# A change to a kernel

A Trainium2 kernel in raw Bass. Each change is traced through the code before it is run; then its result is given, and at the end why.

## The inputs

From the reference program:

~~~python
D_MODEL = 1024
BATCH = 1
SEQ = 512
DEPTH = 1
N_META = 16
BLOCK_Q = 128
EPS = 1e-6
NEG_INF = -1e30
SSM_WIDTH = D_MODEL // 2
SSM_GROUP = 16
SSM_GROUPS = SSM_WIDTH // SSM_GROUP
SSM_STATE = 64
DT_MIN = 1e-3
DT_MAX = 1e-1
ATT_HEADS = 4
QK_DIM = 64
V_DIM = 2 * QK_DIM
ATT_WIDTH = ATT_HEADS * V_DIM
QK_COLS = ATT_HEADS * 2 * QK_DIM
IN_COLS = SSM_WIDTH + 2 * QK_COLS + ATT_WIDTH + 2 * D_MODEL
SPLITS = (SSM_WIDTH,
          SSM_WIDTH + QK_COLS,
          SSM_WIDTH + 2 * QK_COLS,
          SSM_WIDTH + 2 * QK_COLS + ATT_WIDTH,
          SSM_WIDTH + 2 * QK_COLS + ATT_WIDTH + D_MODEL)
D_FF = ((8 * D_MODEL // 3 + 127) // 128) * 128
CONV_W = 3
DEPTH_2 = 2
GLA_HEADS = 4
GLA_DK = D_MODEL // 2 // GLA_HEADS
GLA_DV = D_MODEL // GLA_HEADS
GLA_GATE_RANK = 16
GLA_TAU = 16.0
GLA_CHUNK = 64
NSA_HEADS = 16
NSA_GROUPS = 4
NSA_HPG = NSA_HEADS // NSA_GROUPS
NSA_HEAD_DIM = D_MODEL // NSA_HEADS
CMP_BLOCK = 32
CMP_STRIDE = 16
CMP_HIDDEN = 256
SLC_BLOCK = 64
def setup_inputs(seed=0):
    out = dict(first_inputs(seed))
    for name, value in second_inputs(seed + 1).items():
        if name != "x":
            out[name + "_2"] = value
    return out
def setup_inputs(seed=0):
    import zlib
    import numpy as np
    out = dict(_drawn_inputs(seed))
    spreads = {}
    factors = {'ssm_a_re': 200.0,
     'ssm_glu_b': 8.0,
     'conv_b': 3.193,
     'gla_norm_g_2': 3.464,
     'nsa_cmp_pe_2': 3.792,
     'ssm_a_im': 10.739,
     'ssm_log_dt': 2.73,
     'ssm_b_re': 11.721,
     'ssm_b_im': 19.061,
     'ssm_c_re': 11.363,
     'ssm_c_im': 14.065}
    for name, (base, spread) in spreads.items():
        noise = np.random.default_rng([zlib.crc32(name.encode()), seed]).standard_normal(out[name].shape)
        drawn = base * np.exp(spread * noise) if base else spread * noise
        out[name] = __import__('jax').numpy.asarray(drawn.astype(out[name].dtype))
    for name, factor in factors.items():
        out[name] = (out[name] * factor).astype(out[name].dtype)
    return out
~~~

## The kernel

This version passes the check below. Parts that the changes do not touch are left out, as marked.

~~~python
from contextlib import ExitStack, contextmanager
import itertools
import math
import numpy as np
import concourse.bass as bass
from concourse import mybir
F32 = mybir.dt.float32
I32 = mybir.dt.int32
U32 = mybir.dt.uint32
F32R = mybir.dt.float32r
BF16 = mybir.dt.bfloat16
ALU = mybir.AluOpType
ACT = mybir.ActivationFunctionType
AX = mybir.AxisListType
P = 128
D = 1024
KD = D // P
SEQ = 512
META = 16
T1 = SEQ + META
HALF = T1 // 2
TT = SEQ // P
# ... lines 23 to 32 left out
GH = 4
NH = 16
NG = 4
NCMP = 31
NE = 16
# ... lines 38 to 40 left out
NB = SEQ // P + NGRP - 1
# ... lines 42 to 46 left out
NX = SEQ // P - 1
SPLITS = 5
def constants():
# ... lines 50 to 66 left out
    pos = np.arange(SEQ).reshape(TT, P)
# ... lines 68 to 71 left out
    s["restart"] = np.broadcast_to((np.arange(SEQ) % 64 != 0).astype(np.float32), (P, SEQ))
# ... lines 73 to 83 left out
    s["cos"], s["sin"] = rope(np.arange(SEQ))
# ... lines 85 to 94 left out
    thr = [[[128.0 * k if g2 < g else 1e9 for k in range(1, SEQ // P)] for g2 in range(NGRP)] for g in range(NGRP)]
# ... lines 96 to 121 left out
        self.place, self.before, self.last, self.n_ring = [], [], [None] * RING, 0
# ... lines 123 to 191 left out
class Router:
    def __init__(self, K, tag, layer, xT, bank):
        self.K, self.nc, self.ps, self.xT, self.bank, self.base = K, K.nc, K.ps, xT, bank, K.n_normed
# ... lines 195 to 204 left out
        self.hi_done, self.lo_done = K.sems(tag, "hi_done", "lo_done")
        self.loaded, self.padded, self.turned, self.evac, self.evac_v, self.part_done, self.part_out, self.lg_done, self.rh_done, self.rl_done = K.sems(
            tag, "loaded", "padded", "turned", "evac", "evac_v", "part_done", "part_out", "lg_done", "rh_done", "rl_done")
    def keep_warm(self, n, bank, c0=0):
# ... lines 209 to 231 left out
    def load(self, pool):
        self.nc.gpsimd.memset(self.wr[:, :, NE:32], 0.0).then_inc(self.padded, 1)
        pool.dma_start(self.wr[:, :, 0:NE], self.K.A["moe_w_router_2"].rearrange("(k p) e -> p k e", p=P)).then_inc(self.loaded, 16)
        pool.dma_start(self.pick[:], self.K.const(2, "pick")).then_inc(self.loaded, 16)
# ... lines 236 to 246 left out
    def partial(self, pe, u):
        if u == 0:
            pe.wait_ge(self.loaded, 32)
# ... lines 250 to 283 left out
    def scalar_end(self, act, junk, centred):
# ... lines 285 to 291 left out
        self.K.square_root(act, 0, junk, centred)
        self.K.square_root(act, 1, junk, centred)
        self.round_x(act, 0)
        self.K.square_root(act, 2, junk, centred)
# ... lines 296 to 298 left out
        self.K.square_root(act, 3, junk, centred)
# ... lines 300 to 314 left out
def dense(x):
    return x[:].rearrange("p k c -> p (k c)")[:, 0:KD * SEQ].rearrange("p (k c) -> p k c", k=KD)
# ... lines 317 to 328 left out
class Program:
    def __init__(self, nc, A, places1, places2, root):
        self.nc, self.A, self.p1, self.p2, self.root, self.stage_sems = nc, A, places1, places2, root, []
        self.offset = {}
        self.ps = root.enter_context(nc.psum_tensor("ps", [P, 8, 512], F32))
# ... lines 334 to 342 left out
        self.W = Weights(self.ring, self.sems("slab_landed", *range(RING + EXTRA)), self.sem("slab_used"))
# ... lines 344 to 363 left out
    def sems(self, tag, *names):
        return [self.sem(f"{tag}_{x}") for x in names]
# ... lines 366 to 411 left out
        A = self.A
# ... lines 413 to 461 left out
    def norm_stage(self, tag, gam, bet, dstT=None, dstT_lo=None, to_dram=None):
        nc, ps, W, h, st = self.nc, self.ps, self.W, self.h, self.lst
        with self.new_stage() as ctx:
            normed, turned, evac, lo_out, own = self.sems(tag, "normed", "turned", "evac", "lo_out", "own")
# ... lines 466 to 507 left out
    def residual(self, link, t, new, centred, scale=ALPHA):
        st, y = self.lst, self.h[:, t, :].rearrange("p (a c) -> p a c", a=2)
        link(self.nc.vector.scalar_tensor_tensor(y, y, scale, new, ALU.mult, ALU.add, accum_out=st[:, 3, t:t + 1]))
        self.nc.vector.tensor_scalar(st[:, 4, t:t + 1], st[:, 3, t:t + 1], -1 / D, None, ALU.mult).then_inc(centred, 1)
    def squares(self, act, junk, centred):
        for t in range(TT):
            act.wait_ge(centred, t + 1)
# ... lines 515 to 526 left out
    def square_root(self, act, t, junk, centred):
        lst = self.lst
        act.wait_ge(centred, t + 1)
# ... lines 530 to 535 left out
    def norm_tile(self, dve, link, t, tmp, gam, bet, centred):
        x, lst = self.h[:, t, :], self.lst
        dve.wait_ge(centred, t + 1)
# ... lines 539 to 569 left out
    def front_stage(self, m):
        nc, ps, W, A, h = self.nc, self.ps, self.W, self.A, self.h
        with self.new_stage() as ctx:
# ... lines 573 to 605 left out
            x_in, u_in, t_in, y_stored = (self.sems("fr_" + n, *range(c)) for n, c in (("x_in", 6), ("u_in", 4), ("t_in", 4), ("y_stored", 4)))
            (a_in, c_in, b_in, g_in, m_in, lam_in, zeroed, start, a_turned, sin_in, sin_out, padded, c_turned, c_out, rs, normed, turned, evac, low,
             lam_sum, lam_exp, proj_out, v_read, vt_built, vt_done, vt_out, r_built, k_done, k_out, x_done, x_out, x_read,
             s_out, y_done, y_out, sq_done, r_done, q_out, u_stored, k_stored, own, actown) = self.sems(
                "fr", "a_in", "c_in", "b_in", "g_in", "m_in", "lam_in", "zeroed", "start", "a_turned", "sin_in", "sin_out", "padded", "c_turned",
# ... lines 611 to 620 left out
            a_loads = [(an[:, 0], A["ssm_a_re"].rearrange("o (j g) p -> (o j) (g p)", g=2)),
                       (an[:, 1], A["ssm_a_im"].rearrange("o (j g) p -> (o j) (g p)", g=2)),
                       (ldt, A["ssm_log_dt"][0].partition_broadcast(P))]
# ... lines 624 to 629 left out
            lam_loads = [(lam4[:, i, :], A[n][0].partition_broadcast(P)) for i, n in enumerate(("lam_q1", "lam_k1", "lam_q2", "lam_k2"))]
# ... lines 631 to 773 left out
            def _(act):
                for to, frm in a_loads:
                    act.dma_start(to, frm).then_inc(a_in, 16)
                act.preload_act_table_set("natural_log_exp_and_others")
                act.wait_ge(zeroed, 4)
# ... lines 779 to 798 left out
                for what, i in moves:
# ... lines 800 to 846 left out
                    elif what == "k":
                        act.wait_ge(k_done, i + 1)
                        if i == 0:
                            act.wait_ge(zeroed, 4)
# ... lines 851 to 863 left out
            def _(pool):
                nc.gpsimd.memset(eps, EPS).then_inc(zeroed, 1)
                nc.gpsimd.memset(st[:, 0, :], 0.0).then_inc(zeroed, 1)
                nc.gpsimd.memset(Kp[:], 0.0).then_inc(zeroed, 1)
                nc.gpsimd.memset(bpad[:], 0.0).then_inc(zeroed, 1)
                for t in range(TT):
                    pool.wait_ge(x_in[1 + t], 16)
                for to, frm in b_loads:
                    pool.dma_start(to, frm).then_inc(b_in, 16)
                for to, frm in lam_loads:
                    pool.dma_start(to, frm).then_inc(lam_in, 16)
                for to, frm in m_loads:
                    pool.dma_start(to, frm).then_inc(m_in, 16)
# ... lines 877 to 918 left out
            def _(dve):
# ... lines 920 to 1023 left out
                dve.wait_ge(zeroed, 4)
# ... lines 1025 to 1135 left out
            def _(sp):
                for n, (to, frm) in enumerate(x_loads):
                    sp.dma_start(to, frm).then_inc(x_in[n], 16)
                for to, frm in c_loads:
                    sp.dma_start(to, frm).then_inc(c_in, 16)
                sp.dma_start(g1, A["norm1_g"][0].partition_broadcast(P)).then_inc(g_in, 16)
                W.send(sp)
    def attend_stage(self, m):
        nc, ps, W = self.nc, self.ps, self.W
# ... lines 1145 to 1153 left out
        with self.new_stage() as ctx:
# ... lines 1155 to 1160 left out
            m_done, s_done, s_read, maxed, exped, w_done, t_done, t_out, o_done, o_out, own = self.sems(
# ... lines 1162 to 1166 left out
            def _(pe):
                def attention(it):
# ... lines 1169 to 1187 left out
                    if 0 <= u < N:
# ... lines 1189 to 1193 left out
                        for b in range(i + 1):
                            n, c0 = KT[b]
                            to = ps[0:n, 2, 0:nq] if b == 0 else ps[:, 3, P * (b - 1):P * (b - 1) + nq]
                            ins = nc.tensor.transpose(to, w[0:nq, u % 2, c0:c0 + n], self.ident[0:nq, 0:nq])
# ... lines 1198 to 1304 left out
            def _(pool):
# ... lines 1306 to 1309 left out
                for to, frm in m["mx_loads"]:
                    pool.dma_start(to, frm).then_inc(m["mx_loaded"], 16)
# ... lines 1312 to 1317 left out
    def mix_stage(self, m):
        nc, ps, W, A, h = self.nc, self.ps, self.W, self.A, self.h
        with self.new_stage() as ctx:
# ... lines 1321 to 1326 left out
            mean128, gb, sub, loads, loaded = m["mean128"], m["gb"], m["sub"], m["mx_loads"], m["mx_loaded"]
            eps = sb(ctx, "mx_eps", [P, 1])
            sq = h[:].rearrange("p t d -> p (t d)")[:, 0:H1 * T1].rearrange("p (a c) -> p a c", a=H1)
            (start, sq_done, r_done, at_done, at_hi, at_lo, y_hi, y_lo, ys_done, ys_hi, ys_lo, mx_hi, m_out, u_out,
             dve_out, gated, x_in, own, actown) = self.sems(
# ... lines 1332 to 1339 left out
            xs0, xs1 = self.over("fd_xs0", [P, 2, SEQ], "n2_g"), self.over("fd_xs1", [P, 2, 2, SEQ], "uT", (FFN_LINE - self.offset["uT"]) % LINE)
            xh0 = self.over("fd_xh0", [P, 2, SEQ], "mx_yl", 2 * T1 * 4 + (FFN_LINE - self.offset["mx_yl"] - 2 * T1 * 4) % LINE)
# ... lines 1342 to 1344 left out
            def glu(i, n=1):
                y, i = (gT, i) if i < 16 else (g_more, i - 16)
                return y[:, i:i + n, 0:SEQ]
            (loaded2, h_added, rs, normed, turned, xt_hi, xt_lo, o_read, a_done, a_out, b_done, c_done, ge_done, g_done, f_hi, f_lo,
             xs_hi, xs_lo, dn_read, y_done, y_added, x_turned, x_hi, x_lo, o_done) = self.sems(
                "ff", "loaded", "h_added", "rs", "normed", "turned", "xt_hi", "xt_lo", "o_read", "a_done", "a_out", "b_done", "c_done",
                "ge_done", "g_done", "f_hi", "f_lo", "xs_hi", "xs_lo", "dn_read", "y_done", "y_added", "x_turned", "x_hi", "x_lo", "o_done")
            loads2 = [(g2[:], A["norm2_g"][0].partition_broadcast(P))]
# ... lines 1353 to 1376 left out
            def _(pe):
# ... lines 1378 to 1384 left out
                pe.wait_ge(loaded, 16 * len(loads))
# ... lines 1386 to 1495 left out
            def _(act):
# ... lines 1497 to 1503 left out
                act.wait_ge(loaded, 16 * len(loads))
                for i in range(4):
# ... lines 1506 to 1508 left out
                    nc.scalar.activation(sg[:, i % 2].rearrange("p (a c) -> p a c", a=2), pair(at["u", i]), ACT.Sigmoid,
                                         bias=gb[:, i:i + 1]).then_inc(u_out, 1)
# ... lines 1511 to 1586 left out
            def _(pool):
# ... lines 1588 to 1592 left out
                for to, frm in loads2:
                    pool.dma_start(to, frm).then_inc(loaded2, 16)
            @block.vector
            def _(dve):
# ... lines 1597 to 1606 left out
                dve.wait_ge(loaded, 16 * len(loads))
# ... lines 1608 to 1673 left out
                for it in range(FT + 1):
                    if it:
                        F.lo(dve, it + 2)
                    if it < FT:
# ... lines 1678 to 1681 left out
                        link(V.tensor_scalar(c_[:, s], a[:, 2:2 + SEQ], cw[:, 0, it:it + 1], cw[:, 3, it:it + 1], ALU.mult, ALU.add))
                        link(V.scalar_tensor_tensor(c_[:, s], a[:, 3:3 + SEQ], cw[:, 1, it:it + 1], c_[:, s], ALU.mult, ALU.add))
                        V.scalar_tensor_tensor(c_[:, s], a[:, 4:4 + SEQ], cw[:, 2, it:it + 1], c_[:, s], ALU.mult, ALU.add).then_inc(c_done, 1)
# ... lines 1685 to 1707 left out
    def first_block(self, x):
        A, sb = self.A, self.sb
        with ExitStack() as at:
            flat = self.h[:].rearrange("p t d -> p (t d)")
            m = {"hT": x[0], "hlo": x[1], "uT": sb(at, "uT", [P, 4, T1]), "mlam": sb(at, "mlam", [P, 1]),
                 "v": flat[:, 0:2560].rearrange("p (b c) -> p b c", b=TT + 1),
                 "oT": flat[:, 2560:2560 + H1 * T1].rearrange("p (a c) -> p a c", a=H1), "qkT": self.sb_line(at, "qkT", [P, 8, T1], FFN_LINE)}
            ws = self.sb_line(at, "mx_ws", [P, 2, 2, 2048], FFN_LINE)
            hi_done, lo_done, m["proj_done"], m["gate_done"], m["gate_out"], m["pr_done"], m["mx_done"], m["mx_lo"], m["y_in"], m["mx_loaded"], m["alibi_in"] = self.sems(
                "mx", "hi_done", "lo_done", "proj_done", "gate_done", "gate_out", "pr_done", "mx_done", "mx_lo", "y_in", "loaded", "alibi_in")
            f = {z[0:2]: c for c, z in enumerate(FRONT)}
            turn = {z: c for c, z in enumerate(mix_turns())}
            read = [(m["proj_done"], f["p", 2 * i + 1] + 1) for i in range(6)] + [(m["proj_done"], f["t", 5 * j + 4] + 1) for j in range(2)]
            read += [(m["gate_done"], 4 * q + 4) for q in range(8)] + [(m["pr_done"], turn["u", 3] + 1)]
            read += [(m["pr_done"], turn[z, i] + 1) for z in "sa" for i in (3, 7)]
            homes, free_by = Split.in_turn(ws, 21, read)
            m["alibi"] = sb(at, "xs_alibi", [P, T1])
            m["ws"], m["read"] = ws, read
            with ExitStack() as fr:
                m["S"] = Split(self.W, self.nc, homes, self.n_in + self.n_glu + self.n_so + self.n_ao + self.n_o, [2048] * 25,
                               hi_done, lo_done, free_by)
                self.front_stage(m)
            m["gT"] = sb(at, "gT", [P, 16, T1])
            m["mean128"], m["gb"], m["sub"] = sb(at, "mean128", [P, P]), sb(at, "mx_gb", [P, 4]), sb(at, "mx_sub", [P, 1])
            m["mx_loads"] = [(m["mean128"][:], self.const(1, "mean128")),
                             (m["gb"][:], A["ssm_glu_b"].rearrange("o (t p) -> p (o t)", p=P)),
                             (m["sub"][:], A["subln_g"].rearrange("o p -> p o"))]
            m["spare"] = self.over("ws_qkT", [P, 2, 2048], "qkT")[:]
            wide = self.over("ws_gT", [P, 2, 4224], "gT")
            homes += [ws[:, 1], m["spare"]] + [wide[:, i, 0:4096].rearrange("p (y c) -> p y c", y=2) for i in (1, 0)]
            free_by += [read[19], None, (m["mx_done"], KD), (m["mx_lo"], KD)]
            self.attend_stage(m)
            self.mix_stage(m)
    def gla_project(self, m):
        nc, ps, W, A, h = self.nc, self.ps, self.W, self.A, self.h
        with self.new_stage() as ctx:
# ... lines 1744 to 1750 stand in the diff
            X, e = m["xT"][:, 0:GH], m["xT"][:, GH:2 * GH]
            junk, tmp = nc.alloc_sbuf_tensor_at("gl_junk", [P, D], F32, offset=154176)[:], h[:, TT, :]
            zeros = rT[:, 0:4]
            mn = m["o"][:, 0:GH]
            spare = h[:, TT, :]
            Sm, mask, mean, rr = spare[:, 0:128].rearrange("p (a c) -> p a c", a=2), spare[:, 128:192], spare[:, 192:320], spare[:, 320:832]
            state = kt[:, 0:2].rearrange("p a (b c) -> p (a b) c", c=256)
            gn = sb(ctx, "gl_gn", [P, 2])
            eps = sb(ctx, "gl_eps", [P, 1])
            ws = self.sb_line(ctx, "gp_ws", [P, 2, 2, 2048], 0)
            sq = kt[:, 2:4]
            loaded, start, qk_done, qk_out, low_done, low_out, z_done, z_out, e_done, cs_done, eb_done, dd_done, et_done, \
                v_read, v_done, v_out, r_done, r_out, hi_done, lo_done, e_free, own, actown, kt_done, kt_out, s_done, s_out, kv_done, st_done, \
                o_done, o_out, sq_done, sq_sum, mean_done, mean_out, rs, o_ready, oh_done, ol_done, go_read, y_done, y_out = self.sems(
                    "gp", "loaded", "start", "qk_done", "qk_out", "low_done", "low_out", "z_done", "z_out", "e_done",
# ... lines 1766 to 1772 stand in the diff
                                           + [(v_done, TT)] + [(r_done, 2 * i + 2) for i in range(4)] + [(go_read, i + 1) for i in range(3)])
            S = Split(W, nc, homes, self.n_glow + self.n_gqk + self.n_gv + self.n_gr + self.n_go, [KD * 16] + [2048] * 16, hi_done, lo_done,
                      free_by)
            bank = (5, 6, 7, 0, 1, 2, 3, 4)
            units = [(hd, p) for hd in range(GH) for p in range(4)]
            N = len(units)
            turns = range(-2, N + 3)
# ... lines 1780 to 1786 stand in the diff
            block = ctx.enter_context(nc.Block())
            def rows(n):
                return slice(64 * (n % 2), 64 * (n % 2) + 64)
            def head_of(it):
                return (it - 6) // 4 if 6 <= it <= N + 2 and (it - 6) % 4 == 0 else None
# ... lines 1792 to 1801 stand in the diff
                        pe.wait_ge(z_out, i - 3)
                    self.fm_product3(w, (i % 2) * P, x, ps[:, bank[i], :], qk_done)
                self.tm_product3(pe, S, 5, 4, x, v_read, v_done, lambda t: pe.wait_ge(qk_out, (5, 7, 8, 8)[t]))
                def groups(it):
                    if it < 0:
                        pe.wait_ge(e_free, 1)
                        pe.wait_ge(v_out, it + 4)
                        for hd in (2 * it + 4, 2 * it + 5):
                            for t in range(TT):
                                ins = nc.tensor.transpose(ps[:, 2 + hd, P * t:P * t + P], kt[:, hd, t * P:(t + 1) * P], self.ident[:])
                            ins.then_inc(kt_done, 1)
                        yield
                    if 0 <= it < N:
                        hd, p = units[it]
                        if it == 0:
                            pe.wait_ge(kt_out, GH)
                        else:
                            pe.wait_ge(s_out, it)
                        for n in (2 * p, 2 * p + 1):
                            c = slice(64 * n, 64 * n + 64)
                            ins = nc.tensor.matmul(ps[rows(n), 2, 0:64], kn[:, hd, c], qd[:, hd, c], start=True, stop=True)
                        ins.then_inc(s_done, 1)
                        if it:
                            pe.wait_ge(st_done, 2 * it)
                        for n in (2 * p, 2 * p + 1):
                            nc.tensor.matmul(ps[:, 4 + n % 2, 0:256], ktok[rows(n), p, hd * P:(hd + 1) * P],
                                             v[rows(n), p, 256 * hd:256 * hd + 256], start=True, stop=True).then_inc(kv_done, 1)
                        yield
                    if 1 <= it <= N:
                        hd, p = units[it - 1]
                        pe.wait_ge(s_out, it)
                        pe.wait_ge(st_done, 2 * it - 1)
                        if it == 1:
                            pe.wait_ge(v_out, TT)
                        else:
# ... lines 1837 to 1856 left out
                    n_step = 0
                    for n_pass, x_pass in enumerate(passes[it]):
                        j, k = divmod(x_pass, 24)
                        if k == 0:
                            w = S.both(pe, 9 + j // 2, slab_view(KD, 256))
                            if j >= 2:
                                pe.wait_ge(r_out, j - 1)
                            else:
                                pe.wait_ge(v_out, 1)
                        a, b = THREE[k % 3]
                        k //= 3
                        ins = nc.tensor.matmul(ps[:, j % 2, :], w[a][:, k, (j % 2) * P:(j % 2) * P + P], x[b][:, k].bitcast(F32R),
                                               start=(k == 0 and a == b), stop=(k == KD - 1 and a == 1))
                        if k == KD - 1 and a == 1:
                            ins.then_inc(r_done, 1)
                        if n_step * len(passes[it]) <= total * n_pass and n_step < total:
                            next(todo)
                            n_step += 1
                    for _ in todo:
                        pass
                def bank_free(t):
                    if t == 0:
                        pe.wait_ge(r_out, 8)
                    elif t == 1:
                        pe.wait_ge(st_done, 2 * N)
                    elif t == 2:
                        pe.wait_ge(o_out, N)
                    else:
                        pe.wait_ge(s_out, N)
                        pe.wait_ge(mean_out, GH)
                self.out_product3(pe, S, 13, lambda a, k: (oh[:, GH * (k % 2) + k // 2], ol[:, k])[a], ybank,
                                  lambda hd: pe.wait_ge(ol_done, 2 * hd + 2), bank_free, go_read, y_done, lambda: R.turn(pe, 0))
                R.after_product(pe)
            @block.scalar
            def _(act):
# ... lines 1892 to 1898 stand in the diff
                link = Chain(act, actown)
                def evacuate(i):
                    act.wait_ge(qk_done, i + 1)
                    nc.scalar.copy((qd if i < 4 else kt)[:, i % 4, :], ps[:, bank[i], :]).then_inc(qk_out, 1)
                for hd in range(GH):
                    act.wait_ge(z_out, hd + 1)
                    link(nc.scalar.activation(e[:, hd], e[:, hd], ACT.Exp, scale=-1.0))
                    nc.scalar.activation(e[:, hd], e[:, hd], ACT.Ln, bias=one[:]).then_inc(e_done, 1)
                for i in range(4):
                    evacuate(i)
                    if i % 2:
                        S.hi(act, 3 + i // 2)
                for hd in range(GH):
                    act.wait_ge(cs_done, hd + 1)
                    nc.scalar.activation(e[:, hd], X[:, hd], ACT.Exp, scale=1 / 16).then_inc(eb_done, 1)
                    act.wait_ge(dd_done, hd + 1)
                    nc.scalar.activation(kn[:, hd], X[:, hd], ACT.Exp, scale=-1 / 16).then_inc(eb_done, 1)
                    nc.scalar.activation(mn[:, hd], mn[:, hd], ACT.Exp, scale=-1 / 16).then_inc(et_done, 1)
                for i in range(4, 8):
                    evacuate(i)
                    if i % 2:
                        S.hi(act, 3 + i // 2)
                for q in range(7, 10):
                    S.hi(act, q)
                act.wait_ge(e_free, 1)
                for t in range(TT):
                    act.wait_ge(v_done, t + 1)
                    nc.scalar.copy(v[:, t, :].rearrange("p (a c) -> p a c", a=2), ps[:, 2 * t:2 * t + 2, :]).then_inc(v_out, 1)
                S.hi(act, 10)
                for it in range(-2, N + 5):
                    if it < 0:
                        for hd in (2 * it + 4, 2 * it + 5):
                            act.wait_ge(kt_done, hd + 1)
                            nc.scalar.copy(ktok[:, :, hd * P:(hd + 1) * P], ps[:, 2 + hd, :].rearrange("p (t c) -> p t c", t=TT)).then_inc(kt_out, 1)
# ... lines 1933 to 1941 left out
                            nc.scalar.activation(sq, oT[:, 2 * hd:2 * hd + 2], ACT.Square).then_inc(sq_done, 1)
                    for j in tiles_of[it]:
                        act.wait_ge(r_done, j + 1)
                        nc.scalar.activation(rT[:, j], ps[:, j % 2, :], ACT.Silu).then_inc(r_out, 1)
                        if j % 2:
                            S.hi(act, 11 + j // 2)
                    hd = head_of(it)
                    if hd is not None:
                        act.preload_act_table_set("natural_log_exp_and_others")
                        act.wait_ge(mean_done, hd + 1)
                        if hd:
                            act.wait_ge(o_ready, 2 * hd)
                        nc.scalar.activation(rr, ps[:, 3, :], ACT.Ln, bias=eps[:]).then_inc(mean_out, 1)
                        act.wait_ge(mean_out, hd + 1)
                        nc.scalar.activation(rr, rr, ACT.Exp, scale=-0.5).then_inc(rs, 1)
                    hd = head_of(it - 2)
                    if hd is not None:
                        for a in range(2):
                            act.wait_ge(o_ready, 2 * hd + a + 1)
                            nc.scalar.copy(oh[:, GH * a + hd].bitcast(F32R), oT[:, 2 * hd + a]).then_inc(oh_done, 1)
                act.wait_ge(r_out, 8)
                R.hi_ahead(act, 0)
                R.hi_ahead(act, 1)
                for q in range(15, 17):
                    S.hi(act, q)
                act.preload_act_table_set("natural_log_exp_and_others")
                act.wait_ge(y_done, 1)
                R.scalar_end(act, junk, centred)
            @block.vector
            def _(dve):
                link = Chain(dve, own)
                V = nc.vector
                V.memset(one[:], 1.0).then_inc(start, 1)
                V.memset(eps[:], LN_EPS).then_inc(start, 1)
                V.memset(mean, 1 / 256).then_inc(start, 1)
# ... lines 1977 to 1982 stand in the diff
                    link(V.tensor_scalar(X[:, hd], ps[:, 1 + hd, :], bg[:, hd:hd + 1], None, ALU.add))
                    link(V.tensor_scalar(mn[:, hd], X[:, hd], 0.0, None, ALU.min))
                    V.scalar_tensor_tensor(e[:, hd], mn[:, hd], -2.0, X[:, hd], ALU.mult, ALU.add).then_inc(z_out, 1)
                S.lo(dve, 2)
                for hd in range(GH):
                    dve.wait_ge(e_done, hd + 1)
                    dve.wait_ge(z_out, GH)
                    link(V.tensor_tensor(mn[:, hd], mn[:, hd], e[:, hd], ALU.subtract))
                    V.tensor_tensor_scan(X[:, hd], restart, mn[:, hd], 0.0, ALU.mult, ALU.add).then_inc(cs_done, 1)
                    dve.wait_ge(cs_done, hd + 1)
                    c3 = X[:, hd].rearrange("p (n t) -> p n t", t=64)
                    V.tensor_tensor(mn[:, hd].rearrange("p (n t) -> p n t", t=64), c3,
                                    c3[:, :, 63:64].broadcast_to([P, 8, 64]), ALU.subtract).then_inc(dd_done, 1)
                for q in range(3, 7):
                    S.lo(dve, q)
                dve.wait_ge(qk_out, 8)
                for hd in range(GH):
                    if hd == 2:
                        S.lo(dve, 7)
                    dve.wait_ge(eb_done, 2 * hd + 2)
                    V.tensor_copy(m["dec"][:, hd, :], e[:, hd].rearrange("p (n t) -> p n t", t=64)[:, :, 63]).then_inc(own, 1)
                    V.scalar_tensor_tensor(qd[:, hd], qd[:, hd], float(P) ** -0.5, e[:, hd], ALU.mult, ALU.mult).then_inc(own, 1)
                    V.tensor_tensor(kn[:, hd], kt[:, hd], kn[:, hd], ALU.mult).then_inc(own, 1)
                    link.n += 3
                    dve.wait_ge(own, link.n)
                    dve.wait_ge(et_done, hd + 1)
                    ins = V.tensor_tensor(kt[:, hd], kt[:, hd], mn[:, hd], ALU.mult)
                    if hd < GH - 1:
                        link(ins)
                    else:
                        ins.then_inc(e_free, 1)
                for q in range(8, 11):
                    S.lo(dve, q)
                for it in range(N + 6):
                    if it < N:
# ... lines 2018 to 2031 left out
                                if n % 2 and it:
                                    dve.wait_ge(o_done, it)
                                V.scalar_tensor_tensor(new, state[:, n % 4], m["dec"][:, hd, n:n + 1], ps[:, 4 + n % 2, 0:256],
                                                       ALU.mult, ALU.add).then_inc(st_done, 1)
                    if head_of(it + 1) is not None:
                        dve.wait_ge(sq_done, head_of(it + 1) + 1)
                        V.tensor_tensor(sq[:, 0], sq[:, 0], sq[:, 1], ALU.add).then_inc(sq_sum, 1)
                    for j in tiles_of[it]:
                        if j % 2:
                            S.lo(dve, 11 + j // 2)
                    hd = head_of(it - 1)
                    if hd is not None:
                        dve.wait_ge(rs, hd + 1)
                        for a in range(2):
                            y = oT[:, 2 * hd + a]
                            link(V.scalar_tensor_tensor(y, y, gn[:, a:a + 1], rr, ALU.mult, ALU.mult))
                            dve.wait_ge(r_out, 2 * hd + a + 1)
                            V.tensor_tensor(y, y, rT[:, 2 * hd + a], ALU.mult).then_inc(o_ready, 1)
                    hd = head_of(it - 3)
                    if hd is not None:
                        for a in range(2):
                            dve.wait_ge(oh_done, 2 * hd + a + 1)
                            V.tensor_tensor(ol[:, 2 * hd + a].bitcast(F32R), oT[:, 2 * hd + a], oh[:, GH * a + hd], ALU.subtract).then_inc(ol_done, 1)
                R.lo_ahead(dve, 0)
                R.lo_ahead(dve, 1)
                for q in range(15, 17):
                    S.lo(dve, q)
                link(V.memset(self.lneps[:], LN_EPS))
                link(V.memset(self.lst[:], 0.0))
                for t in range(TT):
                    dve.wait_ge(y_done, t + 1)
                    self.residual(link, t, ps[:, ybank[t]:ybank[t] + 2, :], centred)
                    if t == 0:
                        dve.wait_ge(self.ln_in, 32 * self.n_ln)
                    self.norm_tile(dve, link, t, tmp, m["gb"][:, 0], m["gb"][:, 1], centred)
# ... lines 2067 to 2072 stand in the diff
                for to, frm in m["ln_loads"]:
                    pool.dma_start(to, frm).then_inc(self.ln_in, 16)
                pool.wait_ge(r_done, 8)
                R.load(pool)
                pool.wait_ge(o_ready, 2 * GH)
                zero = zeros[:, 0:2].rearrange("p a c -> p (a c)")
                nc.gpsimd.memset(zeros, 0.0).then_inc(zeroed, 1)
                pool.wait_ge(zeroed, 1)
                for blk in range(2, NB):
                    pool.dma_start(self.x_slots[P * blk:P * (blk + 1), :], zero).then_inc(self.zeros_in, 16)
                pool.dma_start(self.y_slots[P * (NB - 2):P * NB, :].rearrange("(b p) d -> p b d", p=P),
                               zeros.rearrange("p (b a) c -> p b (a c)", b=2)).then_inc(self.zeros_in, 16)
                pool.dma_start(self.g_slots.rearrange("(b p) e -> p b e", p=P), zero[:, 0:NB * EG].rearrange("p (b e) -> p b e", e=EG))\
                    .then_inc(self.zeros_in, 16)
            @block.sync
            def _(sp):
                W.send(sp)
    def moe_stage(self, tag, units, next_held, xT, yb, first, ln_loads, br, mc, R):
        nc, ps, W, A, h = self.nc, self.ps, self.W, self.A, self.h
        with self.new_stage() as ctx:
            sb = self.sb
            s, biased, sel, w, gate = (sb(ctx, f"{tag}_{n}", [P, TT * NE]) for n in ("s", "biased", "sel", "w", "gate"))
            beats = sb(ctx, tag + "_beats", [P, 4, 16, 4])
            top, high = sb(ctx, tag + "_top", [P, 16, 3]), sb(ctx, tag + "_high", [P, 16, 2])
            gs, eq, over = (sb(ctx, f"{tag}_{n}", [P, 16]) for n in ("gs", "eq", "over"))
            gm = sb(ctx, tag + "_gm", [P, 2, TT])
            gsel = sb(ctx, tag + "_gsel", [P, 20], BF16)
            wsum = sb(ctx, tag + "_wsum", [P, 2, TT])
            c0 = self.p2["before"][0]
            before, blockno, home_of, thr, further, first_of = (
                mc[:, self.p2[n][0] - c0:self.p2[n][1] - c0] for n in ("before", "block", "home", "thr", "further", "first"))
            slots_ = sb(ctx, tag + "_slots", [P, 2 * P])
            slots = slots_[:]
            earlier, ones = sb(ctx, tag + "_earlier", [P, P], BF16), sb(ctx, tag + "_ones", [P, P], BF16)
            above = sb(ctx, tag + "_above", [P, NGRP * NGRP * NX])
# ... lines 2108 to 2125 left out
            hot, xp_done, xp_out, gate_done, gw_done, aown = self.sems(
# ... lines 2127 to 2129 left out
            hot_done, hot_out, yh_out, yl_out, back_done, centred = self.sems(
                tag, "hot_done", "hot_out", "yh_out", "yl_out", "back_done", "centred")
# ... lines 2132 to 2135 left out
            turned_hot = [hot_flat[:, SEQ:2 * SEQ], hot_flat[:, 0:SEQ]]
# ... lines 2137 to 2140 left out
            (loaded, ones_set, s_out, g_done, cum_done, gid_done, slot_done, sent, xt_done, xt_hi, xt_lo,
             slab_read, sg_out, h_done, t_done, t_hi, t_lo, d_done, y_out, y_in, h_out, own) = self.sems(
                tag, "loaded", "ones_set", "s_out", "g_done", "cum_done", "gid_done", "slot_done",
                "sent", "xt_done", "xt_hi", "xt_lo", "slab_read", "sg_out", "h_done", "t_done",
                "t_hi", "t_lo", "d_done", "y_out", "y_in", "h_out", "own")
            x_in, y_stored = self.sems(tag + "_x_in", 0, 1), self.sems(tag + "_y_stored", 0, 1)
            loads = [(slots, self.const(2, "slots"))]
# ... lines 2148 to 2285 left out
            def _(act):
# ... lines 2287 to 2382 left out
                self.squares(act, xb[:, 0, 0:D], centred)
            @block.gpsimd
            def _(pool):
# ... lines 2386 to 2403 left out
                for to, frm in ln_loads:
                    pool.dma_start(to, frm).then_inc(ln_in, 16)
            @block.vector
            def _(dve):
# ... lines 2408 to 2442 left out
                link(V.tensor_tensor(by4(biased, TT), by4(s, TT), br[:].unsqueeze(1).broadcast_to([P, TT, NE]), ALU.add))
# ... lines 2444 to 2467 left out
                dve.wait_ge(loaded, 16 * len(loads))
# ... lines 2469 to 2546 left out
                for t in range(TT):
                    dve.wait_ge(back_done, t + 1)
                    self.residual(link, t, returned(t), centred, 1.0)
                self.centre_first(dve, link, yb[:, 0])
            @block.sync
            def _(sp):
                for to, frm in loads:
                    sp.dma_start(to, frm).then_inc(loaded, 16)
# ... lines 2555 to 2559 left out
    def second_block(self, out, held):
        A, sb = self.A, self.sb
        with ExitStack() as ctx:
            c0, c1 = self.p2["before"][0], self.p2["first"][1]
            mc, br = sb(ctx, "moe_consts", [P, c1 - c0]), sb(ctx, "moe_br", [P, NE])
            xT = sb(ctx, "xT", [P, KD, SEQ])
            gb = sb(ctx, "ln_gb", [P, 2, D])
            g, b = gb[:, 0], gb[:, 1]
            h = self.h
            self.lst, self.lneps = sb(ctx, "ln_stats", [P, 5, TT]), sb(ctx, "ln_eps", [P, 1])
            def ln_loads(i, j):
                return [(g, A["ln_g_2"][i, j].partition_broadcast(P)), (b, A["ln_b_2"][i, j].partition_broadcast(P))]
            self.recycle_semaphores()
            with ExitStack() as gl:
                m = {"mc": mc, "mc_from": A["const2"][:, c0:c1], "br": br, "xT": xT, "gb": gb, "v": xT[:].rearrange("p (t a) c -> p t (a c)", t=TT),
                     "xh": dense(held.x[0]), "xl": dense(held.x[1])}
                with ExitStack() as first:
                    m.update({n: sb(first, "g_" + n, [P, c, SEQ]) for n, c in (("o", KD), ("qd", GH), ("kn", GH))})
                m.update({n: sb(gl, "g_" + n, [P, c, SEQ]) for n, c in (("ol", KD), ("oh", KD), ("r", KD), ("kt", GH))})
                m["dec"] = sb(gl, "dec", [P, GH, 8])
# ... lines 2580 to 2582 left out
            self.moe_stage("m0", self.n_moe[0], self.n_moe[1][NGRP * EG][0], xT, gb, True, ln_loads(0, 1), br, mc, m["router"])
            self.W.extra = None
            self.recycle_semaphores()
            self.nsa(xT, gb, ln_loads(1, 0))
            self.moe_stage("m1", self.n_moe[1], None, xT, gb, False, ln_loads(1, 1), br, mc, self.router)
            self.norm_stage("l3", g, b, to_dram=out[0])
    def nsa(self, xT, gb, next_loads):
        sb = self.sb
        m = {"xT": xT, "gb": gb, "ln_loads": next_loads}
        with ExitStack() as at:
            m.update({"qT": sb(at, "nqT", [P, KD, SEQ]), "kd": sb(at, "nkd", [P, 2, NG, SEQ]),
# ... lines 2594 to 2597 left out
            with ExitStack() as cc:
                m.update({"o": sb(cc, "no_o", [P, TT, D]), "xh": sb(cc, "nxh", [P, KD, SEQ]), "xl": sb(cc, "nxl", [P, KD, SEQ])})
# ... lines 2600 to 2607 left out
    def nsa_project(self, m):
        nc, ps, W, A, h = self.nc, self.ps, self.W, self.A, self.h
        with self.new_stage() as ctx:
            sb = self.sb
            x, kd = (m["xh"], m["xl"]), m["kd"]
            raw, t2 = (m["gb"][:, i].rearrange("p (a c) -> p a c", a=2) for i in range(2))
            cos, sin = h[:, TT, 0:SEQ], h[:, TT, SEQ:2 * SEQ]
# ... lines 2615 to 2619 left out
            loaded, pr_done, raw_out, sw_done, rope_done, kc_out, dup, paired, own, cosd, g_done, g_out, g_turned, v_done, v_out, hi_done, lo_done = \
                self.sems("np", "loaded", "pr_done", "raw_out", "sw_done", "rope_done", "kc_out", "dup", "paired", "own", "cos_done",
                          "g_done", "g_out", "g_turned", "v_done", "v_out", "hi_done", "lo_done")
            normed, turned, x_hi, x_lo = self.sems("np", "normed", "turned", "x_hi", "x_lo")
            loads = [(cos, self.const(2, "cos")), (sin, self.const(2, "sin")), (swap[:], self.const(2, "swap"))]
            loads += [(pe_[64 * g:64 * g + 64, :], A["nsa_cmp_pe_2"].rearrange("o t d -> d (o t)")) for g in range(2)]
# ... lines 2626 to 2641 left out
            def _(pe):
# ... lines 2643 to 2674 left out
                for it in range(NT + 1):
# ... lines 2676 to 2688 left out
                    if u >= 0 and tiles[u][0] == "rope":
                        r = nrope[u]
                        if r == 0:
                            pe.wait_ge(loaded, 16 * len(loads))
# ... lines 2693 to 2736 left out
            def _(dve):
                link = Chain(dve, own)
                V = nc.vector
                def norm(t):
                    if t >= 2:
                        self.centre(dve, link, m["gb"][:, 0], t)
                    V.scalar_tensor_tensor(h[:, t, :], h[:, t, :], self.lst[:, 2, t:t + 1], m["gb"][:, 1], ALU.mult, ALU.add).then_inc(normed, 1)
# ... lines 2744 to 2763 left out
                dve.wait_ge(loaded, 16 * len(loads))
# ... lines 2765 to 2801 left out
            def _(pool):
                for to, frm in loads:
                    pool.dma_start(to, frm).then_inc(loaded, 16)
            @block.sync
            def _(sp):
                W.send(sp, self.n_nq[0] + 1)
                for kv in range(2):
                    sp.wait_ge(kc_out, 2 * kv + 2)
                    for half in range(2):
                        for gp in range(2):
                            for e in range(2):
                                for u in range(2):
                                    to = m["kpair"][kv][half][64 * e:64 * e + 64, 0:1024].rearrange("p (t g n) -> p g t n", t=8, g=NG)
                                    sp.dma_start(to[:, 2 * u + gp], kc[64 * gp:64 * gp + 64, kv, half, u, e, :]
# ... lines 2816 to 2825 left out
    def nsa_compress(self, m):
        nc, ps, W, A = self.nc, self.ps, self.W, self.A
        with self.new_stage() as ctx:
# ... lines 2829 to 2839 left out
            loaded, h_done, h_out, turned, h1_out, rep_done, k_done, k_out, sw_done, v_done, v_out, zeroed, own = self.sems(
                "cm", "loaded", "h_done", "h_out", "turned", "h1_out", "rep_done", "k_done", "k_out", "sw_done", "v_done", "v_out",
                "zeroed", "own")
# ... lines 2843 to 2848 left out
            loads = [(w2k[:, :, 0:64], w2), (w2k[:, :, 64:128], w2),
# ... lines 2850 to 2854 left out
            def _(pe):
# ... lines 2856 to 2877 left out
                pe.wait_ge(loaded, 16 * len(loads))
# ... lines 2879 to 2892 left out
            def _(act):
                for to, frm in loads:
                    act.dma_start(to, frm).then_inc(loaded, 16)
                for to, frm in tables:
                    act.dma_start(to, frm).then_inc(t_loaded, 16)
# ... lines 2898 to 2906 left out
                act.wait_ge(zeroed, 2)
# ... lines 2908 to 2913 left out
            def _(pool):
                nc.gpsimd.memset(h1v[:], 0.0).then_inc(zeroed, 1)
                nc.gpsimd.memset(m["vc"][:], 0.0).then_inc(zeroed, 1)
            @block.vector
            def _(dve):
# ... lines 2919 to 2925 left out
                dve.wait_ge(loaded, 16 * len(loads))
                dve.wait_ge(zeroed, 2)
# ... lines 2928 to 2947 left out
    def nsa_attention(self, m):
        nc, ps, W = self.nc, self.ps, self.W
        with self.new_stage() as ctx:
# ... lines 2951 to 2956 left out
            pT = m["gb"][:].rearrange("p s (e c) -> p s e c", e=2)
            oh, ol = (sb(ctx, "na_" + n, [P, KD, SEQ]) for n in ("oh", "ol"))
# ... lines 2959 to 2961 left out
            s_done, maxed, exped, scaled, t_done, t_out, pv_done, o_done, hi_out, lo_out, \
                hi_done, lo_done, w_read, y_done, centred, own = self.sems(
                    "na", "s_done", "maxed", "exped", "scaled", "t_done", "t_out",
                    "pv_done", "o_done", "hi_out", "lo_out", "hi_done", "lo_done", "w_read", "y_done", "centred", "own")
            c_zeroed, c_read, c_shifted, c_exped, c_scaled = self.sems("nc", "zeroed", "read", "shifted", "exped", "scaled")
# ... lines 2967 to 3047 left out
            def _(act):
# ... lines 3049 to 3085 left out
                R.scalar_end(act, junk, centred)
            @block.vector
            def _(dve):
# ... lines 3089 to 3147 left out
                for t in range(TT):
                    dve.wait_ge(y_done, t + 1)
                    self.residual(link, t, ps[:, 2 * t:2 * t + 2, :], centred)
                    if t == 0:
                        dve.wait_ge(self.ln_in, 32 * self.n_ln)
                    self.norm_tile(dve, link, t, tmp, m["gb"][:, 0], m["gb"][:, 1], centred)
                R.vector_end(dve)
            @block.gpsimd
            def _(pool):
# ... lines 3157 to 3160 left out
                for to, frm in m["ln_loads"]:
                    pool.dma_start(to, frm).then_inc(self.ln_in, 16)
# ... lines 3163 to 3179 left out
def kernel(**inputs):
# ... lines 3181 to 3186 left out
    arrays, A = {}, {}
# ... lines 3188 to 3192 left out
        A[name] = nc.dram_tensor(f"in_{name}", a.shape, _mybir.dt.from_np(a.dtype), kind="ExternalInput").ap()
    out = nc.dram_tensor("out", (1, SEQ, D), F32, kind="ExternalOutput").ap()
# ... lines 3195 to 3197 left out
~~~

## The check

Each version is built for the chip and then run in the instruction-level simulator with its race detector on. The run must end, and the outputs must be finite and agree with the reference within bounds. A version can fail by a data race, a semaphore race, a deadlock, NaN or inf, wrong values, a read of memory that it has not written, or a refusal by the build. The simulator fills memory that was never written with NaN and refuses most reads of bytes that still belong to an earlier tile. The race detector takes semaphore waits and drains, with what follows from them, as order. Queue order serves between TensorE's matmuls and transposes, except in the row-tile case below; on another engine it does not order a compute instruction's write after an earlier compute instruction's read, whatever the distance. It also counts as data races, when nothing orders them, two engines on one PSUM bank and 32-partition quadrant, reads included; two matmuls from different row tiles of one tiling mode into one bank and quadrant; and two Pool instructions in which different Q7 cores both read or both write the same 16 partitions, the cores being counted from each operand's start partition. A wait on an engine's compute instruction covers its earlier compute instructions. Most reads of SBUF or PSUM bytes last written under another tensor's name are refused, padding included.

## Change 1, to the kernel above

~~~diff
--- before.py
+++ after.py
@@ -1744,7 +1744,8 @@
             sb = self.sb
             x, qd, kn, kt, rT, oT = (m["xh"], m["xl"]), m["qd"], m["kn"], m["kt"], m["r"], m["o"]
             v, oh, ol = m["v"], m["oh"], m["ol"]
-            glow, wup, restart = m["gb"][0:16, 0, 0:SEQ], m["gb"][0:16, 0, SEQ:2 * SEQ], m["gb"][:, 1, 0:SEQ]
+            restart = m["gb"][:, 1, 0:SEQ]
+            glow, wup = ([m["gb"][32 * g:32 * g + 16, 0, a:a + n] for g in range(GH)] for a, n in ((0, SEQ), (SEQ, P)))
             ktok = m["gb"][:].rearrange("p a (b c) -> p (a b) c", c=512)
             bg = sb(ctx, "gl_bg", [P, GH])
             one = sb(ctx, "gl_one", [P, 1])
@@ -1766,7 +1767,8 @@
                     "cs_done", "eb_done", "dd_done", "et_done", "v_read", "v_done", "v_out", "r_done", "r_out",
                     "hi_done", "lo_done", "e_free", "own", "act_own", "kt_done", "kt_out", "s_done", "s_out", "kv_done", "st_done",
                     "o_done", "o_out", "sq_done", "sq_sum", "mean_done", "mean_out", "rs", "o_ready", "oh_done", "ol_done", "go_read", "y_done", "y_out")
-            loads = [(m["mc"][:], m["mc_from"]), (m["br"][:], A["moe_b_router_2"].partition_broadcast(P)), (wup, A["gla_w_gate_up_2"][0]), (bg[:], A["gla_b_gate_2"].rearrange("o (t p) -> p (o t)", p=P)),
+            wup_loads = [(wup[hd], A["gla_w_gate_up_2"][0, :, hd * P:(hd + 1) * P]) for hd in range(GH)]
+            loads = [(bg[:], A["gla_b_gate_2"].rearrange("o (t p) -> p (o t)", p=P)), (m["mc"][:], m["mc_from"]), (m["br"][:], A["moe_b_router_2"].partition_broadcast(P)),
                      (restart, self.const(2, "restart")), (mask, self.const(2, "glamask")),
                      (gn[:], A["gla_norm_g_2"].rearrange("o (a p) -> p (o a)", p=P))]
             homes, free_by = Split.in_turn(ws, 17, [(low_done, 1)] + [(qk_done, 2 * i + 2) for i in range(4)] + [(v_read, i + 1) for i in range(3)]
@@ -1780,7 +1782,7 @@
             passes = {it: range(192 * n // len(turns), 192 * (n + 1) // len(turns)) for n, it in enumerate(turns)}
             tiles_of = {it: [j for j in range(8) if it in passes and 24 * j + 23 in passes[it]] for it in range(-2, N + 6)}
             ybank = (0, 4, 6, 2)
-            centred, zeroed = self.sems("gl", "centred", "zeroed")
+            centred, zeroed, low_out_v, wup_in = self.sems("gl", "centred", "zeroed", "low_out_v", "wup_in")
             self.zeros_in = self.sem("zeros_in")
             self.next_ln(2 * TT)
             R = m["router"] = Router(self, "r0", 0, m["xT"], ybank)
@@ -1792,10 +1794,13 @@
             @block.tensor
             def _(pe):
                 self.fm_product3(S.both(pe, 0, slab_view(KD, 16)), 0, x, ps[0:16, 0, :], low_done, m=16)
-                pe.wait_ge(low_out, 1)
-                pe.wait_ge(loaded, 16 * len(loads))
+                pe.wait_ge(wup_in, 16 * GH)
                 for hd in range(GH):
-                    nc.tensor.matmul(ps[:, 1 + hd, :], wup[:, hd * P:(hd + 1) * P], glow, start=True, stop=True).then_inc(z_done, 1)
+                    if hd < 2:
+                        pe.wait_ge(low_out, hd + 1)
+                    else:
+                        pe.wait_ge(low_out_v, hd - 1)
+                    nc.tensor.matmul(ps[:, 1 + hd, :], wup[hd], glow[hd], start=True, stop=True).then_inc(z_done, 1)
                 for i in range(8):
                     w = S.both(pe, 1 + i // 2, slab_view(KD, 256))
                     if i >= 4:
@@ -1892,7 +1897,8 @@
                 S.hi(act, 0)
                 S.hi(act, 1)
                 act.wait_ge(low_done, 1)
-                nc.scalar.copy(glow, ps[0:16, 0, :]).then_inc(low_out, 1)
+                for g in range(2):
+                    nc.scalar.copy(glow[g], ps[0:16, 0, :]).then_inc(low_out, 1)
                 S.hi(act, 2)
                 act.preload_act_table_set("natural_log_exp_and_others")
                 act.wait_ge(start, 3)
@@ -1977,6 +1983,9 @@
                 link(V.memset(Sm, 0.0))
                 S.lo(dve, 0)
                 S.lo(dve, 1)
+                dve.wait_ge(low_out, 1)
+                for g in range(2, GH):
+                    V.tensor_copy(glow[g], glow[0]).then_inc(low_out_v, 1)
                 dve.wait_ge(loaded, 16 * len(loads))
                 for hd in range(GH):
                     dve.wait_ge(z_done, hd + 1)
@@ -2067,6 +2076,8 @@
                 R.vector_end(dve)
             @block.gpsimd
             def _(pool):
+                for to, frm in wup_loads:
+                    pool.dma_start(to, frm).then_inc(wup_in, 16)
                 for to, frm in loads:
                     pool.dma_start(to, frm).then_inc(loaded, 16)
                 pool.wait_ge(st_done, 2 * N)
~~~

### Trace

1. The hunks, in order.
 - Views: `glow` and `wup` become lists of four, at `gb[32g:32g+16, 0, 0:512]` and `gb[32g:32g+16, 0, 512:640]`; `restart` keeps `gb[:, 1, 0:512]`.
 - Loads: `wup` leaves `loads`, `bg` moves to the front, and `wup_loads` holds four DMAs of [16, 128].
 - Semaphores: `low_out_v` and `wup_in` are added.
 - PE: `loaded` is replaced by `wup_in` ≥ 64, and the matmuls wait on `low_out` or `low_out_v` and use row groups 0, 32, 64 and 96 into banks 1 to 4.
 - ACT: two copies of bank 0, to `glow[0]` and `glow[1]`.
 - DVE: two copies of `glow[0]`, to `glow[2]` and `glow[3]`.
 - Pool: `wup_loads` are issued before `loads`.

2. Views and shapes. For g = 0 to 3 the partitions are 0–15, 32–47, 64–79 and 96–111. Columns 0–511 and 512–639 of half 0 are disjoint, and `restart` is in half 1. The source `A["gla_w_gate_up_2"][0, :, hd * P:(hd + 1) * P]` is [16, 128], because `GLA_GATE_RANK = 16` and the old `wup` was [16, 512]. Head 3 takes columns 384–511, the last. Each matmul contracts 16 rows of `wup[hd]` with 16 rows of `glow[hd]`, giving 128 by 512, one full bank. All bytes stay under the one tensor `ln_gb`.

3. Load counts. The old `loads` had seven entries; the new list has `bg`, `mc`, `br`, `restart`, `mask` and `gn`, so six. DVE still waits `16 * len(loads)`, now 96, which only the whole set can reach. `wup_in` receives four increments of 16, and PE waits for 64, the full total. Neither wait can be met by a partial landing.

4. Does PE lose anything with its `loaded` wait? Its printed operands in this stage are the slabs, `x`, `wup`, `glow`, `kt`, `kn`, `qd`, `ktok`, `v`, `oh` and `ol`, with `ident`. Of the six remaining loads, `bg`, `restart` and `gn` are read by DVE in printed lines, after its `loaded` wait; `mask` and its reader sit in lines left out. No printed PE line needs `loaded`, and `wup` has its own wait.

5. Who fills each `glow[hd]` before its matmul? ACT waits `low_done` ≥ 1 and copies twice, so `low_out` is 1 after `glow[0]` and 2 after `glow[1]`. PE hd 0 waits 1 and hd 1 waits 2. DVE waits `low_out` ≥ 1, then writes `glow[2]` and `glow[3]`, raising `low_out_v` to 1 and 2. PE hd 2 waits `hd - 1` = 1, and hd 3 waits 2. Each index matches its producer. Each semaphore has one producing engine with strict FIFO, so the increments are ordered.

6. Could DVE copying `glow[0]` conflict with ACT writing `glow[1]`, or with PE reading `glow[0]`? The first pair is on partitions 0–15 against 32–47; the second is two reads. The DVE writes at 64–79 and 96–111 meet no other access at that time, since `wup` occupies other columns.

7. Is there a cycle with the new DVE wait? `low_out` needs `low_done`, which needs `S.both(pe, 0, ...)`, that is split 0 on ACT and DVE. DVE runs `S.lo(dve, 0)` and `S.lo(dve, 1)` before the new wait, and ACT runs `S.hi` 0 and 1 before its wait. Already DVE's next step was `z_done` ≥ 1, itself downstream of `low_out`. `wup_loads` stand first on Pool with no wait ahead of them. The chain PE low product, ACT, DVE, PE terminates.

8. PSUM. The second ACT copy may still read bank 0 while PE writes bank 1: different banks. Bank 0 is next written by PE at `bank[3]`, i = 3, after the hd 1 wait for `low_out` ≥ 2, so both reads are finished. DVE reads only `glow[0]` in SBUF, not bank 0. DVE reads bank 1 + hd only after `z_done` ≥ hd + 1, and nothing else in the printed lines is writing that bank then.

9. Row tiles. The four matmuls have K = 16 at starts 0, 32, 64 and 96, so they can run concurrently as different row tiles. The danger is two of them in one bank; they write banks 1, 2, 3 and 4. Each is `start=True, stop=True`, so clearing stays within its own bank. Can `z_done` ≥ 1 be met by hd 1 finishing first? The Trainium skill's TensorE page states that matmuls complete in program order even across packed tiles, so the count n means the first n are done. In the same stage `kv_done` already takes one increment from each of two row tiles, `rows(n)` at 0 and 64. The order holds for the semaphore.

10. Legality. Starts 32, 64 and 96 with 16 rows are row positions that the same TensorE page lists. The ACT copy reads PSUM partitions 0–15 and writes SBUF at 32, with one start address per operand. The DVE copies have one SBUF input each, so they are not the two-input cross-quadrant case that can hang. The dtype is fp32 throughout, as before. Semaphores grow by two; the total cannot be formed from the printed lines, because `recycle_semaphores` is left out.

11. Reuse of `gb`. ACT later writes all of it as `ktok`, after `e_free` and `kt_done`. `e_free` comes from DVE after its `glow` copies and scans; `kt_done` comes from PE transposes issued after the four matmuls, and a wait on a compute instruction covers earlier compute instructions of that engine. PE had waited for all four `wup` DMAs before those matmuls, and DVE had waited for `restart`. All old readers and writers are ordered before the overwrite. `ln_loads` come later, after `st_done` ≥ 2N.

12. DVE neighbours. The copies use `low_out_v`, not `link`, so `link.n` and `own` stay in step. The next DVE writes go to `X`, `mn` and `e`, none of which is `gb`.

13. Weighing. No fault appears on any traced path. The riskiest new access is the read of `glow[3]` at row group 96, closed by `pe.wait_ge(low_out_v, hd - 1)` with value 2 and by the separate bank 4. What remains is a possible builder limit on base partition 96 or on the semaphore count, neither shown. The forecast is a pass.

Verdict before the run: it passes the check (chance of passing: 83 in 100).

### Result

The version passed the check. It also gave the right result on a Trainium2 chip.

## Why change 1 passed

A near version failed with a data race:

~~~text
PsumBankConflict: PSUM bank conflict (core 0): Activation READ(ps) and the earlier DVE READ(ps) both use PSUM bank 0, partitions 0-31, and nothing orders them: the earlier instruction is DVE instruction #714 and engine Activation is only synchronized with DVE instructions through #711.
Prior Instruction I-10310 : DVE TensorCopy out=[dt.float32@ln_gb_set+196608:[[2048, 16], [1, 512]]] in=[dt.float32@ps_set:[[4096, 16], [1, 512]]]  update:S[gl_low_out_v]++1
Current Instruction I-10023 : ACT TensorCopy wait:S[gp_low_done]>=1 out=[dt.float32@ln_gb_set:[[2048, 16], [1, 512]]] in=[dt.float32@ps_set:[[4096, 16], [1, 512]]]  update:S[gp_low_out]++1
~~~

From that version to this one (the hunks that bear on the fault; 4 others are left out):

~~~diff
--- before.py
+++ after.py
@@ -1982,7 +1984,7 @@
                 S.lo(dve, 0)
                 S.lo(dve, 1)
-                dve.wait_ge(low_done, 1)
+                dve.wait_ge(low_out, 1)
                 for g in range(2, GH):
-                    V.tensor_copy(glow[g], ps[0:16, 0, :]).then_inc(low_out_v, 1)
+                    V.tensor_copy(glow[g], glow[0]).then_inc(low_out_v, 1)
                 dve.wait_ge(loaded, 16 * len(loads))
                 for hd in range(GH):
~~~

The place most easily broken is PSUM bank 0, partitions 0–15, which holds the low-rank product that must reach four partition groups. In this version only ACT reads it there: `nc.scalar.copy(glow[g], ps[0:16, 0, :])` for g = 0 and 1. DVE makes the other two copies from SBUF, `V.tensor_copy(glow[g], glow[0])`, after `dve.wait_ge(low_out, 1)`, so ACT's second read of bank 0 can overlap DVE's copies harmlessly.

The near version had `dve.wait_ge(low_done, 1)` and `V.tensor_copy(glow[g], ps[0:16, 0, :])`. Both engines then started from the same `low_done`, with nothing between them. The message names the pair: DVE I-10310 and ACT I-10023, both reading `ps` bank 0, partitions 0-31. The DVE output offset 196608 is 96 rows of 2048, so it is the copy to `glow[3]`; the ACT one is the copy to `glow[0]`.

The deciding rule is in the message and in the Trainium skill's PSUM page: two engines may not use one bank and quadrant at once, reads included; on trn2 that page measured the error for ScalarE-read with VectorE-read.

The four matmuls from different row tiles write banks 1 to 4, which keeps them apart, and each waits for its own `glow` copy.

The trace in hindsight. The forecast was right. Step 8 decided it: "DVE reads only `glow[0]` in SBUF, not bank 0", with step 5 supplying the order through `low_out`.

Step 7 has one false phrase: "Already DVE's next step was `z_done` ≥ 1". In the old code `dve.wait_ge(loaded, 16 * len(loads))` came first, and `z_done` after it; the absence of a cycle still follows.

Step 4 is also wrong that `mask` sits in lines left out: its view of `spare` and its load are printed, and only its reader is left out. Step 4 names no reader for `mc` and `br`, and step 10 could not total the semaphores. The pass settles these for the check, along with the doubt in step 13 about partition 96; the chip run gave the right result too.

To carry over. When a change spreads one PSUM result to several partition groups with two engines, check that they do not both read that bank and quadrant after the same producer wait; reads alone conflict, and a copy taken from SBUF behind the first engine's semaphore does not.
